# A change to a kernel

A Trainium2 kernel in Tile for eight cores. Each change is traced through the code before it is run; then its result is given, and at the end why.

## The inputs

From the reference program:

~~~python
D_MODEL = 1024
BATCH = 1
SEQ = 2048
DEPTH = 1
CHUNK = 64
N_META = 16
D_CONV = D_MODEL // 2
N_SB_HEADS = 8
SB_HEAD_DIM = 64
D_SB = N_SB_HEADS * SB_HEAD_DIM
D_MIX = D_CONV + D_SB
CONV_WIDTH = 31
Q_BLOCK = 128
D_IN_PROJ = 3 * D_CONV + 4 * D_SB
RMS_EPS = 1e-6
LN_EPS = 1e-5
kernel_name = "hymba_conformer_stickbreaking_trunk"
_drawn_inputs = setup_float32
def setup_float32(seed: int = 0) -> dict:
    key = jax.random.key(0)
    ks = jax.random.split(key, 12)
    f32 = jnp.float32
    nrm = lambda k, shape, s: jax.random.normal(k, shape, f32) * s
    return {
        "x": nrm(ks[0], (BATCH, SEQ, D_MODEL), 1.0),
        "meta_tokens": nrm(ks[1], (N_META, D_MODEL), 1.0),
        "pre_norm_g": 1.0 + nrm(ks[2], (DEPTH, D_MODEL), 0.02),
        "post_norm_g": 1.0 + nrm(ks[3], (DEPTH, D_MODEL), 0.02),
        "w_in": nrm(ks[4], (DEPTH, D_MODEL, D_IN_PROJ), D_MODEL ** -0.5),
        "conv_w": nrm(ks[5], (DEPTH, CONV_WIDTH, D_CONV), CONV_WIDTH ** -0.5),
        "conv_b": nrm(ks[6], (DEPTH, D_CONV), 0.02),
        "conv_ln_g": 1.0 + nrm(ks[7], (DEPTH, D_CONV), 0.02),
        "conv_ln_b": nrm(ks[8], (DEPTH, D_CONV), 0.02),
        "w_pw2": nrm(ks[9], (DEPTH, D_CONV, D_CONV), D_CONV ** -0.5),
        "b_pw2": nrm(ks[10], (DEPTH, D_CONV), 0.02),
        "w_out": nrm(ks[11], (DEPTH, D_MIX, D_MODEL), D_MIX ** -0.5),
    }
def setup_float32(seed=0):
    import zlib
    import numpy as np
    out = dict(_drawn_inputs(seed))
    spreads = {}
    factors = {'post_norm_g': 4.248,
     'conv_b': 3.023,
     'conv_ln_g': 4.783,
     'conv_ln_b': 5.923,
     'b_pw2': 3.341}
    for name, (base, spread) in spreads.items():
        noise = np.random.default_rng([zlib.crc32(name.encode()), seed]).standard_normal(out[name].shape)
        drawn = base * np.exp(spread * noise) if base else spread * noise
        out[name] = __import__('jax').numpy.asarray(drawn.astype(out[name].dtype))
    for name, factor in factors.items():
        out[name] = (out[name] * factor).astype(out[name].dtype)
    return out
def setup_inputs():
    return {k: jnp.asarray(v).astype(jnp.bfloat16) for k, v in setup_float32(0).items()}
~~~

## The kernel

This version passes the check below.

~~~python
import ml_dtypes
import numpy as np
import concourse.bass as bass
from concourse import mybir
DT = mybir.dt
ALU = mybir.AluOpType
AF = mybir.ActivationFunctionType
BF = DT.bfloat16
F32 = DT.float32
GROUPS = [list(range(8))]
NB = 16
A_BLKS = 8
B1 = 4
B2 = 3
KPAD = 128
def input_shard_spec():
    return {}
def _bf(a):
    return np.asarray(a, dtype=np.float32).astype(ml_dtypes.bfloat16)
def _consts():
    ident = np.eye(128, dtype=np.float32)
    q = np.arange(128)[:, None]
    k = np.arange(128)[None, :]
    neg = np.where(k < q, 0.0, -30000.0).astype(np.float32)
    m32 = (np.arange(128)[:, None] % 32 == np.arange(32)[None, :]).astype(np.float32)
    ones = np.full((128, 128), 1.0 / 512.0, np.float32)
    cst = np.concatenate([ident, neg, m32, ones], axis=1)
    sel = np.zeros((8, 76, 76), np.float32)
    for r in range(8):
        sel[r] = np.eye(76)
        if r == 0:
            sel[r, 0:30, 0:30] = 0
            for j in range(16):
                sel[r, 60 + j, 14 + j] = 1.0
    return _bf(cst), _bf(sel.reshape(8 * 76, 76))
def kernel(tc, ins, outs):
    nc = tc.nc
    out = outs[0]
    out2 = out[0]
    x = ins["x"][0]
    w_in = ins["w_in"][0]
    cst_np, sel_np = _consts()
    cst_d = nc.inline_tensor(cst_np, name="cst_tab")
    sel_d = nc.inline_tensor(sel_np, name="sel_tab")
    pid = nc.sync.partition_id()
    pidv = nc.vector.partition_id()
    pida = nc.scalar.partition_id()
    from contextlib import ExitStack
    es = ExitStack()
    P1 = es.enter_context(tc.tile_pool(name="const", bufs=1))
    W3 = es.enter_context(tc.tile_pool(name="work", bufs=3))
    W2 = es.enter_context(tc.tile_pool(name="work2", bufs=2))
    PZ = es.enter_context(tc.tile_pool(name="pz", bufs=2, space=bass.MemoryType.PSUM))
    PT = es.enter_context(tc.tile_pool(name="pt", bufs=2, space=bass.MemoryType.PSUM))
    PM = es.enter_context(tc.tile_pool(name="pm", bufs=3, space=bass.MemoryType.PSUM))
    PO = es.enter_context(tc.tile_pool(name="po", bufs=1, space=bass.MemoryType.PSUM))
    ET = mybir.EngineType
    es.enter_context(tc.manual_schedule(engines={ET.PE, ET.Activation, ET.DVE}))
    es.enter_context(nc.allow_non_contiguous_dma(reason="small strided loads"))
    def t1(shape, dt, name, tag=None):
        return P1.tile(shape, dt, name=name, tag=tag or name)
    def after(d, first):
        tc.add_manual_dep(d.ins, first.ins.name, mybir.DependencyInfo(mybir.DependencyClass.Sync, mybir.DependencyReason.DATA), reason="dma order")
    umT = t1([128, 8, 128], BF, "umT")
    nc.gpsimd.memset(umT[:], 0.0)
    warm = t1([1, 8], F32, "warm")
    nc.vector.memset(warm[:], 0.0)
    nc.scalar.activation(out=warm[:], in_=warm[:], func=AF.Sigmoid)
    xo = t1([128, 2, 1024], BF, "xo")
    hm = t1([76, 1024], BF, "hm", "T3")
    xv = x.rearrange("(b r p) d -> p r b d", b=2, r=8, p=128)
    nc.sync.dma_start(out=xo[:, 0, :], in_=xv[:, bass.ds(pid, 1), 0, :].rearrange("p r d -> p (r d)"))
    nc.sync.dma_start(out=xo[:, 1, :], in_=xv[:, bass.ds(pid, 1), 1, :].rearrange("p r d -> p (r d)"))
    nc.sync.dma_start(out=hm[0:30, :], in_=x[bass.ds((pid * 128 + 2018) % 2048, 30), :])
    nc.sync.dma_start(out=hm[30:60, :], in_=x[bass.ds(pid * 128 + 994, 30), :])
    cst = t1([128, 416], BF, "cst")
    nc.scalar.dma_start(out=cst[:], in_=cst_d[:, :])
    ident = cst[:, 0:128]
    negm = cst[:, 128:256]
    m32 = cst[:, 256:288]
    ones = cst[:, 288:416]
    vrow = t1([24, 128], BF, "vrow")
    nc.scalar.dma_start(out=vrow[0:8, :], in_=ins["pre_norm_g"][0].rearrange("(a p) -> a p", p=128))
    nc.gpsimd.dma_start(out=hm[60:76, :], in_=ins["meta_tokens"][:, :])
    for j, nm in enumerate(("conv_b", "conv_ln_g", "conv_ln_b", "b_pw2")):
        nc.gpsimd.dma_start(out=vrow[8 + 4 * j:12 + 4 * j, :], in_=ins[nm][0].rearrange("(a p) -> a p", p=128))
    wnat = t1([31, 512], BF, "wnat")
    nc.gpsimd.dma_start(out=wnat[:], in_=ins["conv_w"][0])
    wglu = t1([128, 8, 1536], BF, "wglu", "G")
    wv_ = w_in.rearrange("(k p) n -> p k n", p=128)
    wqkvg = t1([128, 8, 256], BF, "wqkvg")
    for j in range(4):
        q, i = (nc.sync, pid) if j < 2 else (nc.scalar, pida)
        q.dma_start(out=wqkvg[:, :, 64 * j:64 * j + 64], in_=wv_[:, :, bass.ds(i * 64 + 1536 + 512 * j, 64)])
    sel = t1([76, 76], BF, "sel")
    nc.sync.dma_start(out=sel[:], in_=sel_d[bass.ds(pid * 76, 76), :])
    nc.sync.dma_start(out=wglu[:, :, 512:768], in_=wv_[:, :, 512:768])
    wpw2 = t1([128, 4, 512], BF, "wpw2")
    pgb = t1([128, 1024], BF, "pgb")
    pgb2 = t1([128, 512], BF, "pgb2")
    xrB = t1([128, 2, 512], BF, "xrB")
    xrC = t1([128, 1024], BF, "xrC")
    def late_loads(first):
        after(nc.sync.dma_start(out=wpw2[:], in_=ins["w_pw2"][0].rearrange("(k p) n -> p k n", p=128)), first)
        after(nc.sync.dma_start(out=pgb[:], in_=ins["post_norm_g"][0:1, :].to_broadcast([128, 1024])), first)
        for h in range(2):
            after(nc.sync.dma_start(out=pgb2[64 * h:64 * h + 64, :], in_=ins["post_norm_g"][0:1, 512 * h:512 * h + 512].to_broadcast([64, 512])), first)
        for b in range(NB - A_BLKS):
            for h in range(2):
                p, c = 64 * h + 16 * (b % 4), b // 4
                after(nc.sync.dma_start(out=xrB[p:p + 16, c, :], in_=x[bass.ds(pid * 16 + 128 * (A_BLKS + b), 16), 512 * h:512 * h + 512]), first)
        after(nc.sync.dma_start(out=xrC[:], in_=x[128 * 15:2048, :]), first)
    vec = t1([128, 24], F32, "vec")
    g8 = t1([128, 8], F32, "g8")
    convb, lng, lnb, bpw = (vec[:, 8 + 4 * j:12 + 4 * j] for j in range(4))
    vps = PM.tile([128, 8], BF, name="vps", tag="m")
    nc.tensor.transpose(vps[:, :], vrow[0:8, :], ident[0:8, 0:8])
    nc.scalar.activation(out=g8[:], in_=vps[:], func=AF.Copy, scale=32.0)
    mhalf = t1([128, 4], F32, "mhalf")
    nc.gpsimd.memset(mhalf[:], -0.5)
    ss = t1([128, 5], F32, "ss")
    rs = t1([128, 3], F32, "rs")
    un = t1([128, 2, 1024], BF, "un", "T1")
    junkh = t1([128, 1024], BF, "junkh", "T5")
    def rstd(c, m, s2=None):
        a2 = 1024e-6 if s2 is None else ss[0:m, s2:s2 + 1]
        nc.vector.tensor_scalar(out=rs[0:m, c:c + 1], in0=ss[0:m, c:c + 1], scalar1=a2, scalar2=None if s2 is None else 1024e-6, op0=ALU.add, **({} if s2 is None else {"op1": ALU.add}))
        return nc.gpsimd.tensor_tensor(out=rs[0:m, c:c + 1], in0=rs[0:m, c:c + 1], in1=mhalf[0:m, 0:1], op=ALU.pow)
    uh = t1([76, 1024], BF, "uh", "T4")
    for b in range(2):
        nc.scalar.activation(out=un[:, b, 0:512], in_=xo[:, b, 0:512], func=AF.Square, accum_out=ss[:, b:b + 1])
        nc.vector.scalar_tensor_tensor(out=un[:, b, 512:1024], in0=xo[:, b, 512:1024], scalar=1.0, in1=xo[:, b, 512:1024], op0=ALU.mult, op1=ALU.mult, accum_out=ss[:, 3 + b:4 + b])
        rstd(b, 128, 3 + b)
    nc.scalar.activation(out=junkh[0:76, :], in_=hm[:], func=AF.Square, accum_out=ss[0:76, 2:3])
    nc.vector.tensor_scalar(out=un[:, 0, :], in0=xo[:, 0, :], scalar1=rs[:, 0:1], scalar2=None, op0=ALU.mult)
    nc.vector.tensor_scalar(out=un[:, 1, :], in0=xo[:, 1, :], scalar1=rs[:, 1:2], scalar2=None, op0=ALU.mult)
    rs_done = rstd(2, 76)
    def late_pool(inst):
        after(inst, rs_done)
    uT = t1([128, 2, 8, 128], BF, "uT")
    uall = [t1([128, 8, 1024], BF, f"uall{b}") for b in range(2)]
    uT_done, uT_act = {}, {}
    def norm_t(b):
        pt = PT.tile([128, 8, 128], BF, name="pt", tag="pt")
        pt2 = PM.tile([128, 8, 128], BF, name="pt2", tag="m")
        for k in range(8):
            nc.tensor.transpose((pt if k < 5 else pt2)[:, k, :], un[:, b, 128 * k:128 * k + 128], ident)
        uT_done[b] = nc.vector.tensor_tensor(out=uT[:, b, 0:5, :], in0=pt[:, 0:5, :], in1=g8[:, 0:5].unsqueeze(2).to_broadcast([128, 5, 128]), op=ALU.mult)
        for k in range(5, 8):
            uT_act[b] = nc.scalar.activation(out=uT[:, b, k, :], in_=pt2[:, k, :], func=AF.Copy, scale=g8[:, k:k + 1])
    def gather_u(b):
        with tc.collective(replica_groups=GROUPS, shared_outs=[uall[b][:]], sems=1, stream=f"u{b}") as cc:
            inc = cc.remote_dma_broadcast_einops(uall[b][:], uT[:, b, :, :].rearrange("p k t -> p (k t)"), remote_sem=cc.sems[0], repeat="R p f -> S p R f")
            cc.wait_inc(cc.sems[0], inc, acquire=[uall[b][:]])
    def load_glu(lo, hi, *firsts):
        d = nc.sync.dma_start(out=wglu[:, :, lo:hi], in_=wv_[:, :, lo:hi])
        for f in firsts:
            after(d, f)
        return d
    norm_t(0)
    gather_u(0)
    nc.vector.tensor_scalar(out=uh[:], in0=hm[:], scalar1=rs[0:76, 2:3], scalar2=None, op0=ALU.mult)
    norm_t(1)
    load_b = load_glu(768, 1024, uT_done[0], uT_act[0])
    load_glu(0, 512, uT_done[0], uT_act[0])
    mark = nc.gpsimd.memset(uall[1][0:1, 0, 0:8], 0.0)
    after(mark, load_b)
    gather_u(1)
    uav = [uall[b][:].rearrange("p r (k t) -> p r k t", k=8) for b in range(2)]
    def pe_warm(n):
        wm = PZ.tile([128, 512], F32, name="wm", tag="z")
        for _ in range(n):
            nc.tensor.matmul(wm[:, 0:256], ident, cst[:, 0:256], start=True, stop=True)
    pe_warm(6)
    ph = PM.tile([128, 8, 60], F32, name="ph", tag="m")
    pm = PM.tile([128, 8, 16], F32, name="pm", tag="m")
    for k in range(8):
        nc.tensor.matmul(ph[:, k, :], uh[:, 128 * k:128 * k + 128], sel[:, 0:60], start=True, stop=True)
        nc.tensor.matmul(pm[:, k, :], uh[:, 128 * k:128 * k + 128], sel[:, 60:76], start=True, stop=True)
    uhT = t1([128, 8, 60], BF, "uhT")
    nc.vector.tensor_tensor(out=uhT[:], in0=ph[:], in1=g8[:].unsqueeze(2).to_broadcast([128, 8, 60]), op=ALU.mult)
    nc.vector.tensor_tensor(out=umT[:, :, 112:128], in0=pm[:], in1=g8[:].unsqueeze(2).to_broadcast([128, 8, 16]), op=ALU.mult)
    xs = t1([128, 4, 2, 160], BF, "xs")
    late_pool(nc.gpsimd.memset(xs[:, :, :, 158:160], 0.0))
    sgb = t1([128, 4, 2, 158], BF, "sgb")
    X = t1([128, 4, 1280], BF, "X", "X")
    def glu_mm(half, cb):
        pg = PM.tile([128, 2, 158], F32, name="pg", tag="m")
        ws = [wglu[:, k, half + 128 * cb: half + 128 * cb + 128] for k in range(8)]
        for k in range(8):
            nc.tensor.matmul(pg[:, :, 30:158], ws[k], uT[:, :, k, :], start=(k == 0), stop=False, skip_group_check=True)
            if k == 4:
                yield pg
        for k in range(8):
            nc.tensor.matmul(pg[:, :, 0:30], ws[k], uhT[:, k, :].rearrange("p (s t) -> p s t", s=2), start=False, stop=(k == 7), skip_group_check=True)
    def glu_b():
        for cb in range(4):
            for pg in glu_mm(512, cb):
                pass
            nc.scalar.activation(out=sgb[:, cb, :, :], in_=pg[:], func=AF.Sigmoid)
            yield
    def glu_a():
        pg = None
        for cb in range(5):
            if cb:
                last = nc.vector.tensor_tensor(out=xs[:, cb - 1, :, 0:158], in0=pg[:], in1=sgb[:, cb - 1, :, :], op=ALU.mult)
            if cb < 4:
                for pg in glu_mm(0, cb):
                    yield
                yield
        xf = xs[:].rearrange("p c s t -> p (c s t)")
        for r in range(4):
            for g in range(4):
                q = nc.gpsimd if g == 0 or (g == 1 and r < 2) else nc.sync
                q.dma_start(out=X[32 * r:32 * r + 32, g, 0:1276], in_=xf[32 * g:32 * g + 32, r:r + 1276])
        late_loads(last)
        yield
    GB = glu_b()
    next(GB)
    wrep = t1([31, 16, 4, 32], BF, "wrep", "T2")
    late_pool(nc.gpsimd.tensor_copy(wrep[:], wnat[:].rearrange("p (g c) -> p g c", c=32).unsqueeze(2).to_broadcast([31, 16, 4, 32])))
    wps = PM.tile([128, 16, 32], F32, name="wps", tag="m")
    for g in range(16):
        nc.tensor.matmul(wps[:, g, :], wrep[:, g, :, :].rearrange("p f c -> p (f c)"), ident[0:31, 0:32], start=True, stop=True)
    wsel = t1([128, 16, 8], BF, "wsel")
    for r in range(4):
        nc.vector.tensor_copy(wsel[32 * r:32 * r + 32, :, :], wps[32 * r:32 * r + 32, :, :].rearrange("p g (d f) -> p g d f", f=4)[:, :, :, r])
    WD = t1([128, 128, 32], BF, "WD", "WD")
    for c in range(4):
        nc.gpsimd.tensor_tensor(out=WD[:, 32 * c:32 * c + 32, :], in0=wsel[:].rearrange("p g d -> p (g d)")[:, 32 * c:32 * c + 32].unsqueeze(2).to_broadcast([128, 32, 32]),
                                in1=m32.unsqueeze(1).to_broadcast([128, 32, 32]), op=ALU.mult)
    vps2 = PM.tile([128, 24], BF, name="vps2", tag="m")
    nc.tensor.transpose(vps2[:, :], vrow[:], ident[0:24, 0:24])
    nc.scalar.copy(vec[:, 8:24], vps2[:, 8:24])
    qk = t1([128, 2048], BF, "qk")
    kT = t1([128, KPAD + 2048], BF, "kT")
    after(nc.gpsimd.memset(kT[64:128, :], 0.0), uT_done[1])
    vv = t1([128, 17, 64], BF, "vv")
    gs = t1([128, 16, 64], BF, "gs")
    next(GB)
    pkm = PM.tile([128, 16], F32, name="pkm", tag="m")
    for k in range(8):
        nc.tensor.matmul(pkm[0:64, :], wqkvg[:, k, 64:128], umT[:, k, 112:128], start=(k == 0), stop=(k == 7))
    nc.vector.tensor_copy(kT[0:64, 112:128], pkm[0:64, :])
    pvm = PM.tile([128, 64], F32, name="pvm", tag="m")
    for k in range(8):
        nc.tensor.matmul(pvm[:], umT[:, k, :], wqkvg[:, k, 128:192], start=(k == 0), stop=(k == 7))
    nc.vector.tensor_copy(vv[:, 0, :], pvm[:])
    proj_done = {}
    def proj(j):
        b, r0 = j // 2, 4 * (j % 2)
        pq = PM.tile([128, 512], F32, name="pq", tag="m")
        for k in range(8):
            nc.tensor.matmul(pq[:], wqkvg[:, k, 0:128], uav[b][:, r0:r0 + 4, k, :], start=(k == 0), stop=(k == 7))
            if k % 2 == 1:
                yield
        nc.scalar.copy(kT[0:64, KPAD + 512 * j:KPAD + 512 * j + 512], pq[64:128, :])
        proj_done[j] = nc.scalar.copy(qk[:, 512 * j:512 * j + 512], pq[:])
        pv = PM.tile([128, 4, 128], F32, name="pv", tag="m")
        for i in range(4):
            for k in range(8):
                nc.tensor.matmul(pv[:, i, :], uav[b][:, r0 + i, k, :], wqkvg[:, k, 128:256], start=(k == 0), stop=(k == 7))
            yield
        nc.scalar.copy(vv[:, 1 + 4 * j:5 + 4 * j, :], pv[:, :, 0:64])
        sg = W2.tile([128, 4, 64], F32, name="sg")
        nc.scalar.activation(out=sg[:], in_=pv[:, :, 64:128], func=AF.Sigmoid)
        nc.vector.tensor_tensor(out=gs[:, 4 * j:4 * j + 4, :], in0=pv[:, :, 64:128], in1=sg[:], op=ALU.mult)
        yield
    NA = 3
    abufs = []
    for i in range(NA):
        ab = t1([128, KPAD + 2048], BF, f"ab{i}")
        late_pool(nc.gpsimd.memset(ab[:, 0:112], 0.0))
        abufs.append(ab)
    PB = [t1([128, 2072], F32, f"PB{i}") for i in range(2)]
    for pb_ in PB:
        late_pool(nc.gpsimd.memset(pb_[:, 2064:2065], 1.0))
    sA = t1([64, 8, 128], BF, "sA")
    sB1 = t1([64, 8, B1 * 16], BF, "sB1")
    sB2 = t1([64, 8, 64], BF, "sB2")
    late_pool(nc.gpsimd.memset(sB2[:], 0.0))
    fold = t1([128, 2, 64], F32, "fold")
    for h in range(2):
        late_pool(nc.gpsimd.tensor_tensor(out=fold[:, h, :], in0=ident[:, 0:64], in1=ident[:, 64:128], op=ALU.add))
    sC = t1([64, 128], BF, "sC")
    gsT = t1([64, 3, 128], BF, "gsT")
    rA = t1([128, 4, 128], BF, "rA")
    rB1 = t1([128, 4, B1 * 16], BF, "rB1")
    rB2 = t1([128, 4, 64], BF, "rB2")
    rC = t1([128, 4, 128], BF, "rC")
    def chunks(i):
        n = i + 1
        res = []
        while n > 0:
            if n > 4:
                c = 4
            elif n == 4:
                c = 2
            else:
                c = n
            res.append(c)
            n -= c
        return res
    class Chunk:
        pass
    seq = []
    for i in range(NB):
        hi = KPAD + 128 * (i + 1)
        cl = chunks(i)
        done = 0
        for ci, n in enumerate(cl):
            c = Chunk()
            c.i, c.first, c.last, c.hi = i, ci == 0, ci == len(cl) - 1, hi
            c.lo_b = hi - 128 * n
            c.lo = c.lo_b - 16 if c.last else c.lo_b
            c.w = c.hi - c.lo
            c.base = KPAD + 128 * (i + 1) - 2064
            c.b0 = c.lo_b // 128 - (1 if c.last else 0)
            c.nb = n + (1 if c.last else 0)
            c.j0, done = done, done + c.nb
            seq.append(c)
            hi = c.lo_b
    ob = PO.tile([128, 512], F32, name="ob")
    oblk = [ob[:, 64 * i:64 * i + 64] for i in range(2)]
    TB = {A_BLKS + B1 - 1: 0, A_BLKS + B1 + B2 - 1: 1, NB - 1: 2}
    oT = {i: ob[0:64, 128 + 128 * n:256 + 128 * n] for i, n in TB.items()}
    def st_z(c):
        z = PZ.tile([128, 512], F32, name="z", tag="z")
        nc.tensor.matmul(z[:, 0:c.w], qk[:, 128 * c.i:128 * c.i + 128], kT[:, c.lo:c.hi], start=True, stop=not c.first, skip_group_check=True)
        if c.first:
            nc.tensor.matmul(z[:, c.w - 128:c.w], ident, negm, start=False, stop=True, skip_group_check=True)
        c.s = W3.tile([128, 512], F32, name="s")
        nc.scalar.activation(out=c.s[:, 0:c.w], in_=z[:, 0:c.w], func=AF.Sigmoid, scale=-0.125)
    def st_scan(c):
        ab, Pb = abufs[c.i % NA], PB[c.i % 2]
        a0, a1 = c.lo - c.base, c.hi - c.base
        s = c.s
        nc.vector.tensor_tensor_scan(out=Pb[:, a0:a1][:, ::-1], data0=s[:, 0:c.w][:, ::-1], data1=s[:, 0:c.w][:, ::-1],
                                     initial=(1.0 if c.first else Pb[:, a1:a1 + 1]), op0=ALU.mult, op1=ALU.bypass)
        (nc.vector if c is seq[-1] else nc.gpsimd).tensor_tensor(out=ab[:, c.lo:c.hi], in0=Pb[:, a0 + 1:a1 + 1], in1=Pb[:, a0:a1], op=ALU.subtract)
    def st_T(c, dn):
        ab = abufs[c.i % NA] if c else None
        pt = PT.tile([128, 8, 128], BF, name="pt", tag="pt")
        if c:
            for j in range(c.nb):
                nc.tensor.transpose(pt[:, j, :], ab[:, 128 * (c.b0 + j):128 * (c.b0 + j) + 128], ident)
        if dn:
            i = dn.i
            ps = pt[0:64, 7, :]
            pe_last = nc.tensor.transpose(ps, dn.so[:], ident)
        if c:
            c.aT = W3.tile([128, 5, 128], BF, name="aT")
            ev = nc.scalar.copy(c.aT[:, 0:c.nb, :], pt[:, 0:c.nb, :])
            if dn:
                after(ev, pe_last)
        if dn:
            if i < A_BLKS:
                nc.scalar.copy(sA[:, i, :], ps)
            else:
                b, sB = (i - A_BLKS, sB1) if i < A_BLKS + B1 else (i - A_BLKS - B1, sB2)
                nc.scalar.copy(sB[:, :, 16 * b:16 * b + 16], ps.rearrange("d (s t) -> d s t", t=16))
    so_done, sb_done = {}, {}
    def gate_T(*blks):
        pg = PM.tile([128, 3, 128], BF, name="pgT", tag="m")
        for i in blks:
            nc.tensor.transpose(pg[0:64, TB[i], :], gs[:, i, :], ident)
        yield
        nc.scalar.copy(gsT[:], pg[0:64, :, :])
        yield
    def st_av(c):
        o = oblk[c.i % 2]
        for j in range(c.nb):
            if c.i in TB:
                mm = nc.tensor.matmul(oT[c.i], vv[:, c.b0 + j, :], c.aT[:, j, :], start=(c.j0 + j == 0), stop=(c.last and j == c.nb - 1), skip_group_check=True)
            else:
                mm = nc.tensor.matmul(o, c.aT[:, j, :], vv[:, c.b0 + j, :], start=(c.j0 + j == 0), stop=(c.last and j == c.nb - 1), skip_group_check=True)
            if c.j0 + j == 0 and c.i:
                after(mm, so_done[c.i - 1])
    def st_so(c):
        i = c.i
        if i in TB:
            b, dst = (i - A_BLKS, sB1) if i < A_BLKS + B1 else (i - A_BLKS - B1, sB2)
            dst = sC[:] if i == NB - 1 else dst[:, :, 16 * b:16 * b + 16]
            split = (lambda a: a) if i == NB - 1 else (lambda a: a.rearrange("d (s t) -> d s t", t=16))
            so_done[i] = sb_done[i] = nc.vector.tensor_tensor(out=dst, in0=split(oT[i]), in1=split(gsT[:, TB[i], :]), op=ALU.mult)
            return
        c.so = W2.tile([128, 64], BF, name="so")
        so_done[i] = nc.vector.tensor_tensor(out=c.so[:], in0=oblk[i % 2], in1=gs[:, i, :], op=ALU.mult)
    sent = {}
    def exch(dst, src, stream, rearrange=None, repeat=None, sizes=None, first=None):
        with tc.collective(replica_groups=GROUPS, shared_outs=[dst], sems=1, stream=stream) as cc:
            (recv,) = cc.sems
            inc = cc.remote_dma_broadcast_einops(dst, src, remote_sem=recv, rearrange=rearrange, repeat=repeat, sizes=sizes)
            sent[stream] = cc.last_trigger
            if first is not None:
                tc.add_manual_dep(cc.last_trigger.ins, first.ins.name, mybir.DependencyInfo(mybir.DependencyClass.NoSync, mybir.DependencyReason.DATA), reason="send order")
            cc.wait_inc(recv, inc, acquire=[dst])
    cT = t1([128, 2, 4, 128], BF, "cT")
    call = t1([128, 8, 512], BF, "call", "WD")
    def conv_path():
        yy = t1([128, 4, 2, 256], BF, "yy", "T1")
        pc = None
        for cb in range(5):
            if cb:
                nc.scalar.activation(out=yy[:, cb - 1, 0, :], in_=pc[:].rearrange("p s t -> p (s t)"), func=AF.Identity, bias=convb[:, cb - 1:cb])
                nc.scalar.activation(out=yy[:, cb - 1, 1, :], in_=pc[:].rearrange("p s t -> p (s t)"), func=AF.Square, bias=convb[:, cb - 1:cb])
            if cb == 4:
                break
            pc = PM.tile([128, 2, 128], F32, name="pc", tag="m")
            for d in range(8):
                for g in range(4):
                    nc.tensor.matmul(pc[32 * g:32 * g + 32, :, :], WD[:, (cb * 4 + g) * 8 + d, :],
                                     X[:, g, 320 * cb:320 * cb + 320].rearrange("p (s t) -> p s t", s=2)[:, :, 4 * d:4 * d + 128], start=(d == 0), stop=(d == 7),
                                     tile_position=(0, 32 * g), skip_group_check=True)
                if d % 4 == 3:
                    yield
        yield
        pst = PM.tile([128, 2, 256], F32, name="pst", tag="m")
        for cb in range(4):
            nc.tensor.matmul(pst[:].rearrange("p a t -> p (a t)"), ones, yy[:, cb, :, :].rearrange("p a t -> p (a t)"), start=(cb == 0), stop=(cb == 3))
        yield
        mu2 = t1([128, 2, 256], F32, "mu2")
        mub = t1([128, 256], BF, "mub")
        nc.scalar.activation(out=mu2[:, 0, :], in_=pst[:, 0, :], func=AF.Square)
        mu_done = nc.scalar.copy(mub[:], pst[:, 0, :])
        after(nc.vector.tensor_tensor(out=mu2[:, 1, :], in0=pst[:, 1, :], in1=mu2[:, 0, :], op=ALU.subtract), mu_done)
        yield
        vd = t1([128, 2], F32, "vd")
        vj = t1([128, 128], BF, "vj")
        for sg_ in range(2):
            nc.vector.scalar_tensor_tensor(out=vj[:], in0=mu2[:, 1, 128 * sg_:128 * sg_ + 128], scalar=0.0, in1=ident, op0=ALU.max, op1=ALU.mult, accum_out=vd[:, sg_:sg_ + 1])
        vr = t1([128, 2], F32, "vr")
        nc.vector.tensor_scalar(out=vr[:], in0=vd[:], scalar1=1e-5, scalar2=None, op0=ALU.add)
        nc.gpsimd.tensor_tensor(out=vr[:], in0=vr[:], in1=mhalf[:, 0:2], op=ALU.pow)
        yn = t1([128, 4, 256], BF, "yn", "T2")
        yn2 = t1([128, 4, 256], BF, "yn2", "T3")
        sl = t1([128, 4, 256], BF, "sl", "T4")
        lin = t1([128, 4, 256], BF, "lin", "T5")
        cs = t1([128, 4, 256], BF, "cs")
        dd = t1([128, 2, 128], BF, "dd")
        rb = t1([128, 256], BF, "rb")
        nc.vector.tensor_tensor(out=yn[:], in0=yy[:, :, 0, :], in1=mub[:].unsqueeze(1).to_broadcast([128, 4, 256]), op=ALU.subtract)
        yield
        for sg_ in range(2):
            nc.vector.tensor_scalar(out=dd[:, sg_, :], in0=ident, scalar1=vr[:, sg_:sg_ + 1], scalar2=512.0, op0=ALU.mult, op1=ALU.mult)
        yield
        prl = PM.tile([128, 256], F32, name="prl", tag="m")
        nc.tensor.matmul(prl[:], ones, dd[:].rearrange("p s t -> p (s t)"), start=True, stop=True)
        nc.scalar.copy(rb[:], prl[:])
        yield
        nc.vector.tensor_tensor(out=yn2[:], in0=yn[:], in1=rb[:].unsqueeze(1).to_broadcast([128, 4, 256]), op=ALU.mult)
        yield
        for h in range(3):
            if h:
                nc.vector.tensor_tensor(out=cs[:, 2 * h - 2:2 * h, :], in0=lin[:, 2 * h - 2:2 * h, :], in1=sl[:, 2 * h - 2:2 * h, :], op=ALU.mult)
            if h < 2:
                for cb in (2 * h, 2 * h + 1):
                    nc.scalar.activation(out=sl[:, cb, :], in_=yn2[:, cb, :], func=AF.Sigmoid, scale=lng[:, cb:cb + 1], bias=lnb[:, cb:cb + 1])
                    nc.vector.tensor_scalar(out=lin[:, cb, :], in0=yn2[:, cb, :], scalar1=lng[:, cb:cb + 1], scalar2=lnb[:, cb:cb + 1], op0=ALU.mult, op1=ALU.add)
            yield
        pp = None
        for co in range(5):
            if co:
                nc.vector.scalar_tensor_tensor(out=cT[:, :, co - 1, :], in0=pp[:], scalar=bpw[:, co - 1:co], in1=gate[:, co - 1, :, :], op0=ALU.add, op1=ALU.mult)
            if co == 4:
                break
            pp = PM.tile([128, 2, 128], F32, name="pp", tag="m")
            for k in range(4):
                nc.tensor.matmul(pp[:], wpw2[:, k, 128 * co:128 * co + 128], cs[:, k, :], start=(k == 0), stop=(k == 3))
            yield
        exch(call[:], cT[:, 1, :, :].rearrange("p c t -> p (c t)"), "c", repeat="R p f -> S p R f")
        yield
    gate = t1([128, 4, 2, 128], BF, "gate")
    def gate_path():
        pg = None
        for cb in range(5):
            if cb:
                sg = W2.tile([128, 2, 128], F32, name="sgt")
                nc.scalar.activation(out=sg[:], in_=pg[:], func=AF.Sigmoid)
                nc.vector.tensor_tensor(out=gate[:, cb - 1, :, :], in0=pg[:], in1=sg[:], op=ALU.mult)
            if cb == 4:
                break
            pg = PM.tile([128, 2, 128], F32, name="pgt", tag="m")
            for k in range(8):
                nc.tensor.matmul(pg[:], wglu[:, k, 1024 + 128 * cb:1024 + 128 * cb + 128], uT[:, :, k, :], start=(k == 0), stop=(k == 7))
                if k % 4 == 3:
                    yield
        nc.sync.dma_start(out=woc, in_=ins["w_out"][0, 0:512, :].rearrange("(k p) n -> p k n", p=128))
        wosv = ins["w_out"][0, 512:1024, :].rearrange("(h q l) n -> h l q n", h=8, q=4, l=16)
        for h in range(8):
            nc.sync.dma_start(out=wos[16 * h:16 * h + 16, :, :], in_=wosv[h])
        yield
    def outproj(cl, rs_, xres, y, res, tail):
        pz = [PM.tile([128, 512], F32, name="po", tag="m") for _ in range(2)]
        for k in range(4):
            for h in range(2):
                nc.tensor.matmul(pz[h][:], cl(k), woc[:, k, 512 * h:512 * h + 512], start=(k == 0), stop=False)
                if tail or h:
                    yield
        sq = W2.tile([128, 2], F32, name="sq")
        tt = W2.tile([128, 1024], BF, name="tt")
        r = W2.tile([128, 1], F32, name="rr")
        def square(h):
            return nc.scalar.activation(out=tt[:, 512 * h:512 * h + 512], in_=pz[h][:], func=AF.Square, scale=1.0 / 32, accum_out=sq[:, h:h + 1])
        def scaled(h):
            return nc.vector.tensor_tensor(out=tg[:, 512 * h:512 * h + 512], in0=pz[h][:], in1=pgb[:, 512 * h:512 * h + 512], op=ALU.mult)
        if tail:
            tg = t1([128, 1024], BF, "tg", "T1")
        for h in range(2):
            for k in range(4):
                nc.tensor.matmul(pz[h][:], rs_[:, k, :], wos[:, k, 512 * h:512 * h + 512], start=False, stop=(k == 3))
                if k % 2 and not tail:
                    yield
            done = square(h)
            if tail and h == 0:
                after(scaled(0), done)
        yield
        nc.vector.tensor_scalar(out=r[:], in0=sq[:, 0:1], scalar1=sq[:, 1:2], scalar2=1e-6, op0=ALU.add, op1=ALU.add)
        nc.gpsimd.tensor_tensor(out=r[:], in0=r[:], in1=mhalf[:, 0:1], op=ALU.pow)
        yield
        if tail:
            scaled(1)
            nc.scalar.activation(out=tt[:, 512:1024], in_=tg[:, 512:1024], func=AF.Copy, scale=r[:, 0:1])
            nc.vector.scalar_tensor_tensor(out=tt[:, 0:512], in0=tg[:, 0:512], scalar=r[:, 0:1], in1=xres[:, 0:512], op0=ALU.mult, op1=ALU.add)
            res(tt, 0)
            nc.vector.tensor_tensor(out=tt[:, 512:1024], in0=tt[:, 512:1024], in1=xres[:, 512:1024], op=ALU.add)
            res(tt, 1)
        else:
            for h in range(2):
                nc.scalar.activation(out=tt[:, 512 * h:512 * h + 512], in_=pz[h][:], func=AF.Copy, scale=r[:, 0:1])
            yield
            nc.vector.tensor_tensor(out=tt[:, 0:512], in0=tt[:, 0:512], in1=pgb[:, 0:512], op=ALU.mult)
            for h in range(2):
                c = slice(512 * h, 512 * h + 512)
                if h:
                    yield
                    nc.vector.tensor_tensor(out=tt[:, c], in0=tt[:, c], in1=pgb[:, c], op=ALU.mult)
                nc.vector.tensor_tensor(out=y[:, c], in0=tt[:, c], in1=xres[:, c], op=ALU.add)
        yield
    def outproj_b(cl, rs_, xres, y, tail):
        pz = PM.tile([128, 512], F32, name="po", tag="m")
        for k in range(4):
            for h in range(2):
                nc.tensor.matmul(pz[64 * h:64 * h + 64, :], cl(k), woc[:, k, 512 * h:512 * h + 512], start=(k == 0), stop=False, tile_position=(0, 64 * h), skip_group_check=True)
            if k % 2 == 1:
                yield
        for k in range(4):
            for h in range(2):
                nc.tensor.matmul(pz[64 * h:64 * h + 64, :], rs_[:, k, :], wos[:, k, 512 * h:512 * h + 512], start=False, stop=(k == 3), tile_position=(0, 64 * h), skip_group_check=True)
            if k % 2 == 1:
                yield
        sq = W2.tile([128, 2], F32, name="sq")
        tt = W2.tile([128, 512], BF, name="tt")
        r = W2.tile([128, 1], F32, name="rr")
        nc.scalar.activation(out=tt[:], in_=pz[:], func=AF.Square, scale=1.0 / 32, accum_out=sq[:, 0:1])
        yield
        pf = (PZ if tail else PM).tile([128, 512], F32, name="pf", tag="z" if tail else "m")[:, 0:1]
        nc.tensor.matmul(pf, fold[:].rearrange("p h t -> p (h t)"), sq[:, 0:1], start=True, stop=True)
        nc.vector.tensor_scalar(out=r[:], in0=pf, scalar1=1e-6, scalar2=None, op0=ALU.add)
        nc.gpsimd.tensor_tensor(out=r[:], in0=r[:], in1=mhalf[:, 0:1], op=ALU.pow)
        yield
        if tail:
            nc.vector.tensor_tensor(out=tt[:], in0=pz[:], in1=pgb2[:], op=ALU.mult)
            nc.vector.scalar_tensor_tensor(out=y[:], in0=tt[:], scalar=r[:, 0:1], in1=xres, op0=ALU.mult, op1=ALU.add)
        else:
            nc.scalar.activation(out=tt[:], in_=pz[:], func=AF.Copy, scale=r[:, 0:1])
            yield
            nc.vector.tensor_tensor(out=tt[:], in0=tt[:], in1=pgb2[:], op=ALU.mult)
            nc.vector.tensor_tensor(out=y[:], in0=tt[:], in1=xres, op=ALU.add)
        yield
    yA = t1([128, 1024], BF, "yA")
    yB1 = t1([128, 512], BF, "yB1", "T3")
    yB2 = t1([128, 512], BF, "yB2", "T5")
    yAall_ = t1([128, 8, 1024], BF, "yAall_", "uall0")
    yBall_ = t1([128, B1 + B2, 1024], BF, "yBall_", "uall1")
    yAall = yAall_[:]
    yB1all, yB2all = yBall_[:, 0:B1, :], yBall_[:, B1:B1 + B2, :]
    cB = t1([128, 4, 8, 16], BF, "cB")
    callv = call[:].rearrange("p r (c t) -> p r c t", c=4)
    wo = t1([128, 8, 1024], BF, "wo", "G")
    woc, wos = wo[:, 0:4, :], wo[:, 4:8, :]
    def drain(g):
        for _ in g:
            pass
    def copy_c():
        nc.vector.tensor_copy(cB[:], callv[:, :, :, bass.ds(pidv * 16, 16)].rearrange("p b c t -> p c b t"))
        yield
    def send_a():
        exch(rA[:], sA[:].rearrange("d s t -> d (s t)"), "s", rearrange="R (q l) (S f) -> S (R l) q f", sizes={"q": 4, "l": 16})
        yield
    def send_b(r, sb):
        exch(r[:], sb[:].rearrange("d s t -> d (s t)"), "s", rearrange="R (q l) (S f) -> S (R l) q f", sizes={"q": 4, "l": 16})
        yield
    def send_c():
        exch(rC[:], sC[:], "s", repeat="R (q l) t -> S (R l) q t", sizes={"q": 4, "l": 16})
        yield
    def halves(t):
        return [t[:, :, 512 * h:512 * h + 512] for h in range(2)]
    def send_y(name, yall, parts, rows, repeat, sizes=None, joint=False, behind=None):
        rows = rows.rearrange("(b p) d -> p b d", p=128)
        if joint:
            with tc.collective(replica_groups=GROUPS, shared_outs=[yall], sems=1, stream=f"{name}0") as cc:
                inc = sum(cc.remote_dma_broadcast_einops(d, s_, remote_sem=cc.sems[0], repeat=repeat, sizes=sizes) for d, s_ in zip(halves(yall), parts))
                cc.wait_inc(cc.sems[0], inc, acquire=[yall])
            yield
            for h in range(2):
                st = nc.sync.dma_start(out=halves(rows)[h], in_=halves(yall)[h])
                if h:
                    after(st, sb_done[A_BLKS + B1 + B2 - 1])
            yield
            return
        for h in range(2):
            exch(halves(yall)[h], parts[h], f"{name}{h}", repeat=repeat, sizes=sizes, first=sent.get(behind))
            if h == 0:
                yield
        for h in range(2):
            nc.sync.dma_start(out=halves(rows)[h], in_=halves(yall)[h])
        yield
    def send_yb(yall, y, b0, n, **kw):
        return send_y(f"yb{b0}_", yall, [y[64 * h:64 * h + 16 * n, :] for h in range(2)], out2[128 * b0:128 * (b0 + n), :], "R (b t) f -> S (R t) b f", {"b": n, "t": 16}, **kw)
    def store_c(y, h):
        nc.scalar.dma_start(out=out2[1920:2048, 512 * h:512 * h + 512], in_=y[:, 512 * h:512 * h + 512])
    P = [proj(j) for j in range(4)]
    GA, GT, CV = glu_a(), gate_path(), conv_path()
    OA = outproj(lambda k: cT[:, 0, k, :], rA[:], xo[:, 0, :], yA, None, False)
    OB1 = outproj_b(lambda k: cB[:, k, 0:4, :].rearrange("p b t -> p (b t)"), rB1[:], xrB[:, 0, :], yB1, False)
    OB2 = outproj_b(lambda k: cB[:, k, 4:8, :].rearrange("p b t -> p (b t)"), rB2[:], xrB[:, 1, :], yB2, True)
    OC = outproj(lambda k: callv[:, 7, k, :], rC[:], xrC[:], None, store_c, True)
    GG = gate_T(*TB)
    CC, SA, SB1, SB2, SC, SYA = copy_c(), send_a(), send_b(rB1, sB1), send_b(rB2, sB2), send_c(), send_y("ya", yAall, [yA[:, 512 * h:512 * h + 512] for h in range(2)], out2[0:1024, :], "R p f -> S p R f", behind="s")
    SYB1, SYB2 = send_yb(yB1all, yB1, A_BLKS, B1, joint=True), send_yb(yB2all, yB2, A_BLKS + B1, B2, behind="s")
    plan = {}
    def at(g, *ticks):
        for t in ticks:
            plan.setdefault(t, []).append(g)
    early = {}
    def pre(g, *ticks):
        for t in ticks:
            early.setdefault(t, []).append(g)
    at(GB, 0, 0, 0)
    at(GA, 0, 0, 0, 0, 1, 1, 1, 1, 2)
    at(P[1], 1, 2, 2, 2, 3, 3, 3, 4, 4)
    at(P[2], 4, 4, 5, 5, 5, 6, 6, 6, 7)
    at(CV, 7, 7, 7, 8, 8, 8, 9, 9, 9)
    at(CV, *range(10, 19))
    at(GT, 10, 11, 11, 12, 12, 13, 13, 14, 14)
    at(P[3], 15, 15, 16, 16, 17, 17, 18, 18, 19)
    at(SA, 18)
    at(CV, 19, 20, 21, 22, 23)
    at(OA, 22, 23, 24, 24, 25, 25, 26, 26, 27)
    pre(OA, 28, 30, 31, 32)
    at(CC, 27)
    at(GG, 20, 21)
    at(SB1, 30)
    at(SYA, 31, 32)
    at(OB1, 29, 30, 32, 33, 34)
    pre(OB1, 36, 37, 38)
    at(SYB1, 38, 43)
    at(OB2, 35, 37)
    at(SB2, 42)
    at(OC, 43)
    at(OB2, 44, 45)
    at(SC, 46)
    at(OC, 46)
    at(OB2, 46, 47)
    at(OC, 47, 47, 47, 47, 47, 47)
    at(OB2, 48)
    at(SYB2, 50, 50)
    at(OC, 51, 52, 53, 54)
    LAG = 3
    pe_warm(8)
    drain(P[0])
    load_glu(1024, 1536, proj_done[0])
    nch = len(seq)
    for t in range(nch + LAG):
        cur, told, vold, dn = (seq[t - d] if 0 <= t - d < nch else None for d in (0, LAG, LAG + 1, LAG + 2))
        dn = dn if dn and dn.last and dn.i not in TB else None
        tolds = {nch + 1: seq[-2:], nch + 2: []}.get(t, [told])
        volds = {nch + 2: seq[-2:]}.get(t, [vold] if vold else [])
        if cur:
            st_z(cur)
        if t < 28:
            for c in volds:
                st_av(c)
        for c in tolds:
            if c or dn:
                st_T(c, dn)
        if t >= 28:
            for c in volds:
                st_av(c)
        for c in volds:
            if c.last:
                st_so(c)
        for g in early.pop(t, ()):
            next(g, None)
        if cur:
            st_scan(cur)
        for g in plan.pop(t, ()):
            next(g, None)
    for t in sorted({*plan, *early}):
        for g in early.get(t, []) + plan.get(t, []):
            next(g, None)
    for g in [*P, GG, GB, GA, GT, CV, CC, OA, OB1, OB2, OC, SA, SB1, SB2, SC, SYA, SYB1, SYB2]:
        assert next(g, None) is None
    es.close()
~~~

## The check

Each version is built for the chip and then run in the instruction-level simulator with its race detector on. The run must end, and the outputs must be finite and agree with the reference within bounds. A version can fail by a data race, a semaphore race, a deadlock, NaN or inf, wrong values, a read of memory that it has not written, or a refusal by the build. The simulator fills memory that was never written with NaN and refuses most reads of bytes that still belong to an earlier tile. Tile gives a tile its slot at its first write; tiles of one tag take their slots in the order in which the code first writes them, while other ready work may be reordered; a deadlock over slots is found when the kernel is built.

## Change 1, to the kernel above

~~~diff
--- before.py
+++ after.py
@@ -255,7 +255,11 @@
             if k % 2 == 1:
                 yield
         nc.scalar.copy(kT[0:64, KPAD + 512 * j:KPAD + 512 * j + 512], pq[64:128, :])
+        if j == 3:
+            yield
         proj_done[j] = nc.scalar.copy(qk[:, 512 * j:512 * j + 512], pq[:])
+        if j == 3:
+            yield
         pv = PM.tile([128, 4, 128], F32, name="pv", tag="m")
         for i in range(4):
             for k in range(8):
@@ -642,15 +646,15 @@
     at(P[1], 1, 2, 2, 2, 3, 3, 3, 4, 4)
     at(P[2], 4, 4, 5, 5, 5, 6, 6, 6, 7)
     at(CV, 7, 7, 7, 8, 8, 8, 9, 9, 9)
-    at(CV, *range(10, 19))
+    at(CV, 10, 11, 12, 13, 14, 14, 15, 16, 17)
     at(GT, 10, 11, 11, 12, 12, 13, 13, 14, 14)
-    at(P[3], 15, 15, 16, 16, 17, 17, 18, 18, 19)
+    at(P[3], 15, 16, 17, 18, 19, 20, 22, 23, 24, 25, 26)
     at(SA, 18)
-    at(CV, 19, 20, 21, 22, 23)
-    at(OA, 22, 23, 24, 24, 25, 25, 26, 26, 27)
+    at(CV, 18, 19, 20, 21, 22)
+    at(OA, 23, 24, 24, 25, 25, 26, 26, 27, 27)
     pre(OA, 28, 30, 31, 32)
     at(CC, 27)
-    at(GG, 20, 21)
+    at(GG, 27, 28)
     at(SB1, 30)
     at(SYA, 31, 32)
     at(OB1, 29, 30, 32, 33, 34)
~~~

### Trace

1. The diff, in order.
- `proj`: for `j == 3`, a `yield` follows the `kT` copy and another follows the `qk` copy. It touches `pq` (PM, tag "m"), `kT` and `qk`.
- `at(CV, ...)`, nine ticks: 10,11,12,13,14,14,15,16,17. Touches `pst`, `prl` (tag "m") and the conv SBUF tiles.
- `at(P[3], ...)`: eleven ticks, 15-20 and 22-26. Touches `pq`, `pv`, `vv`, `gs`.
- `at(CV, 18..22)`: one tick earlier. Touches `pp`, `cT`, `call`.
- `at(OA, ...)`: 23,24,24,25,25,26,26,27,27. Touches two `po` tiles of tag "m".
- `at(GG, 27, 28)`: was 20, 21. Touches `pgT` (tag "m") and `gsT`.

2. Tick numbers first. `chunks` gives 1,1,1,2,2,2,2,3,3,3,3,4,4,4,4,5 chunks for blocks 0-15, total 44. Block starts are: 7 at 11, 8 at 14, 9 at 17, 10 at 20, 11 at 23 (last 26), 12 at 27, 13 at 31, 14 at 35, 15 at 39.

3. Generator counts, since the code ends with `assert next(g, None) is None`. `proj(3)` yields 4 in the q loop, 2 new, 4 in the v loop, 1 at the end: 11, against 11 ticks. `conv_path`: 8 for the matmuls, then 1 each after the last activation, `pst`, `mu2`, `yn`, `dd`, `prl`, `yn2` (15), 3 in the `h` loop (18), 4 for `pp` (22), 1 after `exch` (23). The plan has 9+9+5 = 23. `OA`: 4+4+1+1+1+1+1 = 13, against 9+4. `gate_T`: 2 against 2. All generators are exhausted.

4. Does block 12 read `qk` and `kT` before they are written? P[3] runs as follows: #1-#4 at 15-18 fill `pq`; #5 at 19 copies `kT[0:64, 1664:2176]`; #6 at 20 copies `qk[:, 1536:2048]`; #7-#10 at 22-25 fill `pv`; #11 at 26 writes `vv[:, 13:17]` and `gs[:, 12:16]`. The first reader is `st_z` of block 12 at tick 27, with `c.hi = 128 + 128*13 = 1792`. Blocks up to 11 read `kT` only below 1664. The writes precede the reads in code order, so Tile adds the waits. `vv[:, 13]` is first read by `st_av` at 27+4 = 31. The suspicion falls.

5. Does the late `gate_T` meet its inputs and its reader? It transposes `gs[:, i, :]` for i = 11, 14, 15. `gs[14]` and `gs[15]` are written at 26 and the transposes run at plan tick 27. The copy `nc.scalar.copy(gsT[:], pg[0:64, :, :])` is emitted at 28. Its first reader is `st_so` of block 11: last chunk 26, taken as `vold` at 26+4 = 30. That leaves two ticks, and the other TB blocks come later.

6. Can the three slots of tag "m" deadlock, now that `pq` and `pv` live longer and `po` and `pgT` open later? PE, ACT and DVE follow code order, so a tile needing a fourth slot would hang if the later work that frees the three earlier tiles stands behind it. The walk:
- Tick 10: `pst`, then `pgt` 0. Tick 11: `pst` read; `pgt` 0 read, `pgt` 1 starts. At most two live.
- Ticks 12-13: one `pgt` at a time.
- Tick 14: CV#14 writes `prl` and reads it into `rb` while `pgt` 3 is open; CV#15 needs no PSUM; GT#8 and #9 finish `pgt` 3. Two live.
- Tick 15: `pq` opens. Tick 18: `pp` 0 opens. Ticks 19-21: each CV step emits the `cT` read of one `pp` before it opens the next. `pq` is last read at 20. Two live.
- Tick 22: P[3] precedes CV in the list; `pv` opens while `pp` 3 is live, then `cT` 3 reads it. Two live.
- Tick 23: OA#1 writes both `po` tiles. With `pv` that makes three, exactly the pool.
- Ticks 24-26: no new tile of this tag; P[3] precedes OA within a tick. At 26 `pv` gets its last reads (`vv` copy, Sigmoid, `gs` product).
- Tick 27: `pgT` takes the freed slot, its readers having been emitted at 26. Three live.
- Tick 28: `pgT` is read. Tick 29: OB1#1 opens one tile, `pgT` being done. Three live.
- Pre 30: OA#11 makes the last reads of both `po` tiles. From there the tenancy is that of the untouched schedule: OB2's `po` at 35, OB1's `pf` at pre 36 and later tiles.
A fourth tile is never demanded ahead of a release. No slot cycle forms.

7. Does a reader of conv data run ahead of its writer? Tick 14 holds CV#14 and #15: `rb` is copied on ScalarE, then `yn2` reads it on VectorE, a dependency Tile sees. `gate` is completed by GT#9 at 14; its first reader is `cT` 0 at 19. `cT` 3 is written at 22 and OA first reads `cT` at 23. `exch(call...)` at 22 follows all `cT` writes; `copy_c` at 27 reads `call` after `wait_inc` with `acquire`.

8. OA against the later stages. #5 at tick 25 reads `rA`, sent at 18 once `sA` block 7 was written at 18 (`dn` = chunk 13). #9 at 27 emits the second `square`; pre 28 takes `rs`, pre 30 the Copy, pre 31 and 32 write the halves of `yA`. SYA at plan 31 and 32 follows each half, and `sent.get("s")` is evaluated after SB1 at 30, as its position is unchanged.

9. Does moving the last `uall1` read to tick 25 collide with a new tenant? `yBall_` takes that tag at SYB1, tick 38, long after, and the collective declares it in `shared_outs`. `yAall_` sits on `uall0`, last read by P[1] at tick 4.

10. PSUM flags and banks. `pq` accumulates over four ticks with other matmuls between; the Trainium skill's PSUM page says a `first_mm` clears only its own bank in the written quadrants, and the others write other banks. In `pv` each of the four groups closes within one step, so a later clear leaves finished data intact. ScalarE reads `pq` at 19 and 20 after its last matmul. No engine pair shares a bank unordered.

11. Semaphores and cores. Collective order stays "s" at 18, "c" at 22, "s" at 30; no stream or increment is added. A cross-core wait would need a sender blocked by its receiver: PE at 25 waits for `rA`, but the send was traced at 18 and depends only on earlier work.

12. Forecast: the riskiest place is the full "m" pool at ticks 23-29, closed by P[3]'s final reads of `pv` at 26 before `pgT` opens at 27, and by the `gsT` copy at 28 before OB1 at 29. No fault was found, so the version is expected to pass.

Verdict before the run: it passes the check (chance of passing: 94 in 100).

### Result

The version passed the check.

## Why change 1 passed

A near version deadlocked:

~~~text
concourse.bass_interp.DeadlockException: Deadlock detected!
Tile yBall__385 (needed by I-1749, InstRemoteDMABroadcastHostgenTriggerAnt from kernel.py::606) is waiting for a slot of tag 'uall1' of pool 'const' (bufs=1); all of that tag's slots are held by uall1_186.
Tile po_1347 (needed by I-1349, InstMatmult from kernel.py::501) is waiting for a slot of tag 'm' of pool 'pm' (bufs=3); all of that tag's slots are held by po_1346, pp_1341, pv_1331.
If the tiles on a line above must be live at the same time, raise bufs= for their tag or give some of them another tag.
[cut]
~~~

From that version to this one:

~~~diff
--- before.py
+++ after.py
@@ -647,10 +647,10 @@
     at(P[2], 4, 4, 5, 5, 5, 6, 6, 6, 7)
     at(CV, 7, 7, 7, 8, 8, 8, 9, 9, 9)
-    at(CV, *range(10, 19))
+    at(CV, 10, 11, 12, 13, 14, 14, 15, 16, 17)
     at(GT, 10, 11, 11, 12, 12, 13, 13, 14, 14)
     at(P[3], 15, 16, 17, 18, 19, 20, 22, 23, 24, 25, 26)
     at(SA, 18)
-    at(CV, 19, 20, 21, 22, 23)
-    at(OA, 22, 23, 24, 24, 25, 25, 26, 26, 27)
+    at(CV, 18, 19, 20, 21, 22)
+    at(OA, 23, 24, 24, 25, 25, 26, 26, 27, 27)
     pre(OA, 28, 30, 31, 32)
     at(CC, 27)
~~~

The tightest place is tag "m" of pool `pm`, which has three slots, at ticks 22 and 23. The PE, ScalarE and VectorE follow code order under `manual_schedule`. A fourth tile therefore hangs if the readers that free the earlier three stand behind it.

P[3] opens `pv` at tick 22 and last reads it at 26. In this version `at(CV, 18, 19, 20, 21, 22)` makes the VectorE read of `pp` 3 at 22. `at(OA, 23, ...)` then opens both `po` tiles at 23, in one step because `if tail or h:` yields only after h = 1. That makes three tiles: `pv`, `po`, `po`.

The near version had CV at 19 to 23 and OA from 22. At tick 22, `pv` was open, CV opened `pp` 3, and OA asked for two `po` tiles, four in all. The message names these: `po_1347` waits while `po_1346`, `pp_1341` and `pv_1331` hold the slots.

The read of `pp` 3 came at 23, behind that tick's `st_scan`, whose `st_z` stood on the PE behind the stuck matmul. The `uall1` line is likely a consequence: P[3]'s remaining `pv` matmuls, which read it, were stuck as well.

The rule comes from the code and the message.

On a chip. No chip run of this version is shown, and a pass in the simulator leaves that open.

The trace in hindsight. Step 6 decided it: its count of "m" tiles at ticks 22 and 23 is the count that the near version's message fails. One slip is in step 8: "pre 28 takes `rs`". That step computes the local tile `r` from `sq`; `rs` is the tile that `rstd` fills. The outcome is unaffected. Step 3 also leans on an assert that tests nothing here: every `yield` of these generators is bare, so `next(g, None)` returns None whether or not a generator is exhausted. Its counts (11, 23, 13 and 2) are right by the code, but the pass does not settle them. The pass settles the reads of `qk`, `vv` and `gsT` in steps 4 and 5 for the simulator.

To carry over. When steps of interleaved generators move between ticks under a manual schedule, list per tick, in plan order, every open tile of each shared PSUM tag and the tick of its last read. Count tiles that one step opens together, such as both `po` tiles.
